# A change to a kernel

A Trainium2 kernel in raw Bass. Each change is traced through the code before it is run; then its result is given, and at the end why.

## The inputs

From the reference program:

~~~python
D_MODEL = 1024
BATCH = 1
SEQ = 256
DEPTH = 2
N_MIXERS = 2
N_META = 16
N_HEADS = 16
QK_NOPE_DIM = 64
QK_ROPE_DIM = 32
QK_HEAD_DIM = QK_NOPE_DIM + QK_ROPE_DIM
V_HEAD_DIM = 64
Q_LORA_RANK = 384
KV_LORA_RANK = 256
ROPE_THETA = 10000.0
Q_BLOCK = 128
POOL_WINDOWS = (2, 4, 8, 16)
N_POOL_GROUPS = len(POOL_WINDOWS)
POOL_GROUP_DIM = D_MODEL // N_POOL_GROUPS
D_FF = 2816
CONV_WIDTH = 3
NORM_EPS = 1e-6
N_MLA_LAYERS = len(range(0, DEPTH, N_MIXERS))
N_POOL_LAYERS = DEPTH - N_MLA_LAYERS
DEPTH_2 = 1
GLA_HEADS = 4
GLA_DK = 64
GLA_DV = 128
GLA_QK_DIM = GLA_HEADS * GLA_DK
GLA_V_DIM = GLA_HEADS * GLA_DV
GATE_RANK = 16
GATE_NORMALIZER = 16.0
CHUNK = 64
CONV_DIM = 512
IN_SPLITS = (GLA_QK_DIM, GLA_QK_DIM, GLA_V_DIM, GLA_V_DIM, GATE_RANK, CONV_DIM, CONV_DIM, CONV_DIM)
IN_DIM = sum(IN_SPLITS)
MIX_DIM = GLA_V_DIM + CONV_DIM
FFN_HIDDEN = int(math.ceil(8 * D_MODEL / 3 / 256) * 256)
PLE_DIM = 256
_drawn_inputs = setup_inputs
def setup_inputs(seed=0):
    out = dict(first_inputs(seed))
    for name, value in second_inputs(seed + 1).items():
        if name != "x":
            out[name + "_2"] = value
    return out
def setup_inputs(seed=0):
    import zlib
    import numpy as np
    out = dict(_drawn_inputs(seed))
    spreads = {}
    factors = {'ffn_conv_b': 4.541, 'b_gate_2': 7.221, 'gn_g_2': 7.096, 'ln2_g_2': 3.187, 'ln3_g_2': 8.0}
    for name, (base, spread) in spreads.items():
        noise = np.random.default_rng([zlib.crc32(name.encode()), seed]).standard_normal(out[name].shape)
        drawn = base * np.exp(spread * noise) if base else spread * noise
        out[name] = __import__('jax').numpy.asarray(drawn.astype(out[name].dtype))
    for name, factor in factors.items():
        out[name] = (out[name] * factor).astype(out[name].dtype)
    return out
~~~

## The kernel

This version passes the check below. Parts that the changes do not touch are left out, as marked.

~~~python
from contextlib import ExitStack
import numpy as np
import concourse.bass as bass
from concourse import mybir
F32 = mybir.dt.float32
F32R = mybir.dt.float32r
BF16 = mybir.dt.bfloat16
I32 = mybir.dt.int32
# ... lines 9 to 15 stand in the diff
DC = D // P
META, SEQ = 16, 256
T1 = META + SEQ
HISTORY = 2
FF = 2816
FC = FF // P
NH, NOPE, ROPE, VD = 16, 64, 32, 64
# ... lines 23 to 25 left out
QT = [(0, 96), (96, 96), (192, 80)]
# ... lines 27 to 32 left out
SCALE = float(NOPE + ROPE) ** -0.5
# ... lines 34 to 41 left out
SLOT = 24 * P
UV_BANKS = (6, 7, 4, 5, 6, 7)
UQN_BANKS = UK_BANKS = (5, 1, 2, 3, 4, 0, 5, 1)
UQR_BANKS = (2, 3, 4, 0)
UQN_PARTS = ((0, 1), (1, 3), (3, 5), (5, 8))
# ... lines 47 to 53 stand in the diff
def token_tiles(T):
    n = -(-T // P)
# ... lines 56 to 60 left out
SQUARES_IN_M = {"a0": T1, "f0": T1, "a1": T1, "f1": SEQ + HISTORY, "g": SEQ, "out": SEQ}
# ... lines 62 to 65 left out
    at = 0
# ... lines 67 to 89 left out
FIRST_UNIT, FIRST_BLOCK, UNITS, BLOCKS = {}, {}, [], []
for _name, _units, _tiles, _blocks, _eng in STREAM:
    FIRST_UNIT[_name], FIRST_BLOCK[_name] = len(UNITS), len(BLOCKS)
# ... lines 93 to 99 left out
        UNITS.append(dict(name=_name, u=_u, tiles=_tiles, first=len(BLOCKS) - _blocks, blocks=_blocks))
# ... lines 101 to 113 left out
    first = n
# ... lines 115 to 117 left out
def vector_cols(n):
    if not pool_share(n):
        return UNITS[n]["tiles"] * P
    return UNITS[n]["tiles"] * P // 3 if UNITS[n]["name"] == "uqn" else (3 * UNITS[n]["tiles"] // 4) * P
# ... lines 122 to 132 left out
    def step(self, name=None):
        self.n += 1
        if name is not None:
            self.marks[name] = (self.engine, self.n, self.label if self.i is not None else None)
        return self.sem, 1
    def now(self):
        return self.sem, self.n if self.i is None else self.i * self.stride + self.n
def program(nc, dram, marks, final):
    ctx = ExitStack()
    with ctx:
        def sb(name, shape, dt=F32, stack=None):
            return (stack or ctx).enter_context(nc.sbuf_tensor(name, shape, dt))
# ... lines 145 to 147 left out
        def done(name, i=None):
            engine, n, loop = marks.get(name, ("scalar", 1, None))
            stride = marks.get(("stride", engine, loop), 1)
            if final and name not in marks:
                raise KeyError(name)
            if isinstance(i, tuple):
                i, n = i[0], n - i[1] * stride
            return step_sems[engine], n if i is None else i * stride + n
        products = sem("products")
        high_parts, low_parts_v, low_parts_g = sem("high_parts"), sem("low_parts_v"), sem("low_parts_g")
        freed = {"v": sem("freed_v"), "a": sem("freed_a")}
        loaded = [sem("weights_loaded_0"), sem("weights_loaded_1")]
# ... lines 160 to 163 left out
        p_in = sem("p_in")
        p_weights_in = sem("p_weights_in")
# ... lines 166 to 168 left out
        raw = [sb(f"raw{s}", [P, SLOT]) for s in range(2)]
        wh = [sb(f"w_high{s}", [P, SLOT], F32R) for s in range(2)]
        wl = [sb(f"w_low{s}", [P, SLOT], F32R) for s in range(2)]
# ... lines 172 to 174 left out
        h = sb("h", [P, DC, T1])
        m = sb("m", [P, DC, T1])
# ... lines 177 to 183 stand in the diff
        over = sb("mean_weights", [P, len(MEAN_OF)])
# ... lines 185 to 190 left out
        cv = sb("conv_out", [P, 2, T1])
        xf = sb("x_full", [P, T1])
        p_products = sb("p_products", [P, DC, SEQ])
        mla = ExitStack()
        Q = sb("q_heads", [P, NH, T1], stack=mla)
# ... lines 196 to 198 left out
        xh = sb("x_high", [P, FC, T1], F32R)
        xl = sb("x_low", [P, FC, T1], F32R)
# ... lines 201 to 211 left out
        rc = sb("row_inv", [96, 3, 3], stack=att)
        Pp = sb("probs", [96, 3, 560], stack=att)
        mask_b = sb("causal_bf16", [96, 96], BF16, stack=att)
        ident_b = sb("ident_bf16", [96, 96], BF16, stack=att)
# ... lines 216 to 224 stand in the diff
        pre = sb("gla_pre", [P, 512])
        suf = sb("gla_suf", [P, 512])
        eq = sb("gla_exp_pre", [P, 512])
# ... lines 228 to 236 left out
        bank = [ctx.enter_context(nc.psum_tensor(f"bank{b}", [P, 512], F32)) for b in range(8)]
# ... lines 238 to 242 left out
        def whole(n):
            return p_raw
        def pcol(name, j=0, n=1):
            return par[:, bass.ds(PCOLS[name] + j, n)]
# ... lines 247 to 253 stand in the diff
        def first_pieces():
            w = UNITS[0]["tiles"] * P // PIECES
            return [slice(p * w, (p + 1) * w) for p in range(PIECES)]
        @block.sync
        def _(sp):
            sp.dma_start(par[:, 0:DC], dram["par"][:, 0:DC]).then_inc(gains_in, 16)
            for p, cols in enumerate(first_pieces()):
                sp.dma_start(h[:, 2 * p:2 * p + 2, :], dram["h0"][:, 2 * p:2 * p + 2, :]).then_inc(h_in[p], 16)
                sp.dma_start(first_weights[:, cols], dram["w_dq"][0, :, cols])\
                    .then_inc(loaded[0] if p == PIECES - 1 else pieces_in[p], 16)
            sp.dma_start(ident[:, :], dram["ident"]).then_inc(ident_in, 16)
# ... lines 265 to 276 left out
            for name, units, tiles, _, _ in STREAM:
                n0, cols, src = FIRST_UNIT[name], tiles * P, dram["w_" + name]
# ... lines 279 to 308 left out
                else:
# ... lines 310 to 313 left out
                    with sp.Fori(0, (units - apart) // 2) as i:
                        for k in range(apart, apart + 2):
                            n = 2 * i + (n0 + k)
                            slot_free(n, pool_share(n0 + k - 2))
                            sp.dma_start(raw[(n0 + k) % 2][:, 0:cols], src[2 * i + k, :, :])\
                                .then_inc(loaded[(n0 + k) % 2], 16)
                if name == "down0":
                    sp.wait_ge(*done("att out 7 low"))
                    sp.dma_start(wm[:, :, :], dram["window_means"]).then_inc(tables_in, 16)
                    sp.dma_start(p_raw, dram["w_pproj"][0, :, :]).then_inc(p_weights_in, 16)
                    sp.wait_ge(*done(f"x full 0 {FC}"))
# ... lines 325 to 330 stand in the diff
            for c in range(0, DC - 2, 2):
                sp.wait_ge(*done(f"final {c + 1}"))
                sp.dma_start(dram["out"][:, c:c + 2, :], m[:, c:c + 2, 0:SEQ]).then_inc(out_written, 16)
            sp.wait_ge(*done(f"final {DC - 2}"))
            sp.dma_start(dram["out"][:, DC - 2, :], m[:, DC - 2, 0:SEQ]).then_inc(out_written, 16)
            sp.wait_ge(out_written, 16 * (DC // 2 + 1))
        def first_half(n):
            return vector_cols(n) // P // 2 * P
# ... lines 339 to 351 left out
        def _(pe):
            S = Steps("tensor", step_sems["tensor"], marks)
            def parts_ready(n, i=None):
                at = n + 1 if i is None else 2 * i + (n + 1)
                pe.wait_ge(high_parts, at)
                pe.wait_ge(low_parts_v, at)
                if pool_share(n):
                    pe.wait_ge(low_parts_g, at)
            def bank_free(b, i=None, stride=0):
                before = BLOCKS[b]["before"]
                if before is not None:
                    x = BLOCKS[before]
                    pe.wait_ge(freed[x["eng"]], x["freed"] if i is None else i * stride + x["freed"])
            def three(out, hi, lo, rhi, rlo, start, stop):
                nc.tensor.matmul(out, hi, rhi, start=start, stop=False)
                nc.tensor.matmul(out, hi, rlo, start=False, stop=False)
                return nc.tensor.matmul(out, lo, rhi, start=False, stop=stop)
            def weights(n, j):
                return wh[n % 2][:, j * P:(j + 1) * P], wl[n % 2][:, j * P:(j + 1) * P]
            def unit(n, T, xs, chunk_ready=None, middle=None, i=None, order=None, first_low=None, between={}):
# ... lines 372 to 379 left out
                for at, k in enumerate(order or range(kc)):
# ... lines 381 to 390 left out
                    if low_ready is not None:
                        for b in range(nb):
                            hi, lo = weights(n, k * nb + b)
# ... lines 394 to 396 left out
                    for b in range(nb):
                        hi, lo = weights(n, k * nb + b)
# ... lines 399 to 404 left out
            def whole_unit(n, T, h_ready):
                U = UNITS[n]
# ... lines 407 to 410 left out
                for k in range(kc):
                    h_ready(k)
                    for b in range(nb):
                        tile = slice((k * nb + b) * P, (k * nb + b + 1) * P)
# ... lines 415 to 420 stand in the diff
                parts_ready(n)
                bank_free(b)
                for _ in range(times):
                    nc.tensor.matmul(bank[BLOCKS[b]["bank"]][:, 0:T1], whole(n)[:, 0:P], whole(n)[:, 0:T1], start=True, stop=True)
            def blocks_in_turn(n, T, operands, kc, first_low=None, first=0, middle=None, between={}):
                U = UNITS[n]
                if first_low is not None:
                    pe.wait_ge(*done(first_low))
                for b in range(U["blocks"]):
# ... lines 430 to 434 left out
                    for k in range(kc):
                        hi, lo = weights(n, k * U["blocks"] + b)
# ... lines 437 to 471 left out
            def norm_rows(name, outs, first=0, signal=None):
                pe.wait_ge(*done(f"{name} inverse"))
                w = norm_height(name)
                for c, out in enumerate(outs):
                    unit_rows = ident if name in BY_SQRT else row_ident
                    last = nc.tensor.matmul(out, ny[0:w, first + c:first + c + 1].to_broadcast([w, P]),
                                            unit_rows[0:w, 0:out.shape[1]], start=True, stop=True)
                last.then_inc(*S.step(signal or f"{name} rows"))
            def keep_busy(n, times):
                b, at = UNITS[n]["first"], first_half(n)
                parts_ready(n)
                bank_free(b)
                for _ in range(times):
                    nc.tensor.matmul(bank[BLOCKS[b]["bank"]][:, 0:T1], wh[n % 2][:, at:at + P], wh[n % 2][:, at:at + T1],
                                     start=True, stop=True)
# ... lines 487 to 489 left out
            def keep_busy_early(n):
                b = UNITS[n]["first"]
                bank_free(b)
                for _ in range(2):
                    nc.tensor.matmul(bank[BLOCKS[b]["bank"]][:, 0:P], ones[:, :], ones[:, :], start=True, stop=True)
            def token_rows(b, n, at=0):
                return [bank[b][:, at + t0:at + t0 + w] for t0, w in token_tiles(n)]
            def latent_rows(b, at=0):
                return [bank[b][:, at + t0:at + t0 + n] for t0, n in TILES]
            def u_ready(name):
                def wait(c):
                    i, k = (c // 2, c % 2) if name == "e" and c < DC - 2 else (None, c)
                    pe.wait_ge(*done(f"{name} u high {k}", i))
                    pe.wait_ge(*done(f"{name} u low {k}", i))
                return wait
            def high_then_low(name):
                return (lambda c: pe.wait_ge(*done(f"{name} u high {c}")),
# ... lines 507 to 521 stand in the diff
                    for k in range(2):
                        unit(n0 + 2 + k, T, us, i=i)
            def ffn_down(l, T):
# ... lines 525 to 532 left out
                with pe.Fori(0, (DC - 2 - ahead) // 2) as i:
                    for k in range(2):
                        unit(n0 + 2 + k, T, (xh, xl), i=i)
                if l < 2:
                    name, n = f"fpost{l}", -(-T // P)
# ... lines 538 to 546 stand in the diff
            pe.wait_ge(*done("constants"))
            n = FIRST_UNIT["dq"]
# ... lines 549 to 699 left out
            last_sums("post0", len(TILES))
            keep_busy_whole(FIRST_UNIT["up0"], 1)
            norm_rows("post0", token_rows(R_BANK, T1))
            keep_busy_whole(FIRST_UNIT["up0"], 2)
# ... lines 704 to 710 stand in the diff
            def pooled(c, tiles, low):
                half, at = c // 4, slice(c * 256, c * 256 + 256)
                for t in tiles:
                    t0, nt_ = QT[t]
# ... lines 715 to 728 left out
                    if c % 4 == 3:
                        last.then_inc(products, 1)
# ... lines 731 to 735 left out
            high_ready, low_ready = high_then_low("a1")
            for c in range(DC):
                tiles = range(len(QT) - c // 4)
                if c < DC // 2:
# ... lines 740 to 745 stand in the diff
                pooled(c, tiles, True)
            pe.wait_ge(*done(f"a1 acc {DC - 3}"))
            nc.tensor.matmul(bank[NORM_BANK][:, 0:len(QT)], eps_w[:, :], ones[:, 0:len(QT)], start=True, stop=False,
                             skip_group_check=True)
            tile_sums(None, acc[:, 0, :])
            for c in (DC - 2, DC - 1):
                pe.wait_ge(*done(f"a1 sq {c}"))
                last = tile_sums(c, m[:, c, :], c == DC - 1)
            last.then_inc(*S.step("a1 sums"))
# ... lines 755 to 758 left out
            for c in range(DC):
                g, z = c // 2, first + c // 4 * len(QT)
                for b in range(z, z + len(QT)) if c % 4 == 0 else ():
                    pe.wait_ge(freed[BLOCKS[b]["eng"]], BLOCKS[b]["freed"])
                b = first + 2 * len(QT) + c
                bank_free(b)
                for t, (t0, nt_) in enumerate(QT):
                    last = nc.tensor.matmul(bank[BLOCKS[b]["bank"]][:, t0:t0 + WIN_COLS[t]],
                                            pz[0:nt_, t, c * P:(c + 1) * P],
# ... lines 768 to 799 stand in the diff
            keep_busy(FIRST_UNIT["gin_a"], 11)
            def level(l):
                if l == DIAGONAL:
                    pe.wait_ge(freed["v"], BLOCKS[FIRST_BLOCK["gin_k"] + 1]["freed"])
# ... lines 804 to 906 left out
        def _(act):
            S = Steps("scalar", step_sems["scalar"], marks)
            def high(n, i=None, first=None, middle=None):
                cols, U = UNITS[n]["tiles"] * P, UNITS[n]
                at = 16 * (n // 2 + 1)
                act.wait_ge(loaded[n % 2], at if i is None else 16 * i + at)
                if n >= 2:
                    at = through(n - 2)
                    act.wait_ge(products, at if i is None else i * 2 * UNITS[n - 2]["blocks"] + at)
                split = first_half(n) if first else 0
                if first:
                    nc.scalar.activation(wh[n % 2][:, 0:split], raw[n % 2][:, 0:split], ACT.Copy).then_inc(*S.step(first))
                if middle:
                    middle()
                nc.scalar.activation(wh[n % 2][:, split:cols], raw[n % 2][:, split:cols], ACT.Copy).then_inc(high_parts, 1)
# ... lines 922 to 931 left out
            def square(name, c, src, T, sem_and_1, k=None, i=None):
                if name in SQUARES_IN_M:
                    nc.scalar.activation(m[:, c, 0:T], src, ACT.Square).then_inc(*sem_and_1)
                    return
                if i is not None and name != "e":
                    act.wait_ge(*done(f"{name} acc {k}", (i, 1)))
                elif i is not None:
                    pass
                elif c >= 2 and name in LOOPED:
                    act.wait_ge(*done(f"{name} acc {c % 2}", (DC - 4) // 2))
                elif c >= 2:
                    act.wait_ge(*done(f"{name} acc {c - 2}"))
                nc.scalar.activation(sq[:, (c if k is None else k) % 2, 0:T], src, ACT.Square).then_inc(*sem_and_1)
            def rms(name, n):
                act.wait_ge(*done(f"{name} sums"))
                w = norm_height(name)
                nc.scalar.activation(nt[0:w, 0:n], bank[NORM_BANK][0:w, 0:n], ACT.Sqrt).then_inc(*S.step(f"{name} rms"))
            def load_table(func):
                nc.scalar.activation(warm[:, :], ident[:, 0:1], func).then_inc(*S.step())
            def u_high(name, c, T, t0, gain, k=None, i=None):
                label = c if k is None else k
                if i is not None:
                    act.wait_ge(*done(f"{name} acc {k}", (i, 1)))
                nc.scalar.activation(uh[:, c, 0:T], h[:, c, t0:t0 + T], ACT.Copy, scale=pcol(gain, c))\
                    .then_inc(*S.step(f"{name} u high {label}"))
                square(name, c, h[:, c, t0:t0 + T], T, S.step(f"{name} sq {label}"), k, i)
# ... lines 958 to 1003 left out
            def ffn_down(l):
# ... lines 1005 to 1012 left out
                for c in range(DC - 2, DC):
# ... lines 1014 to 1023 stand in the diff
                act.wait_ge(products, through(n - 2))
                for c in range(DC // 2):
                    cs = slice(c * 256, (c + 1) * 256)
                    nc.scalar.activation(pool_weights[:, cs], raw[n % 2][:, cs], ACT.Copy, scale=pcol("mix_pre1", c))\
                        .then_inc(*S.step())
                nc.scalar.activation(wh[n % 2][:, at:2 * at], raw[n % 2][:, at:2 * at], ACT.Copy).then_inc(high_parts, 1)
# ... lines 1030 to 1043 left out
            cols = first_pieces()[PIECES - 1]
# ... lines 1045 to 1095 left out
            for s in range(NH + 4):
# ... lines 1097 to 1107 left out
                if s < NH:
                    act.wait_ge(*done(f"neg max {s}"))
                    X, Y = bank[s % 2], bank[2 + s % 2]
                    for t, src in enumerate((X[0:96, 0:96], X[0:96, 96:288], Y[0:80, 0:T1])):
                        nq, at, w = QT[t][1], (0, 96, 288)[t], src.shape[1]
                        step = S.step(f"exp {s}")
                        nc.scalar.activation(Pp[0:nq, s % 3, at:at + w], src, ACT.Exp, bias=nb[0:nq, s % 2, t:t + 1],
                                             scale=SCALE, accum_out=sm[0:nq, s % 3, t:t + 1]).then_inc(*step)
# ... lines 1116 to 1133 left out
            for c in range(DC):
                act.wait_ge(*done(f"f0 h {c}"))
                u_high("f0", c, T1, 0, "ffn_pre0")
# ... lines 1137 to 1156 stand in the diff
                b, nt_ = FIRST_BLOCK["pool"] + half * len(QT) + t, QT[t][1]
                block_done(b)
                nc.scalar.activation(pz[0:nt_, t, half * 512:(half + 1) * 512], bank[BLOCKS[b]["bank"]][0:nt_, :],
                                     ACT.Copy, scale=nr[0:nt_, t:t + 1]).then_inc(freed["a"], 1)
            n = FIRST_UNIT["pool"]
            for c in range(DC):
                b = FIRST_BLOCK["pool"] + 2 * len(QT) + c
                block_done(b)
                nc.scalar.activation(post1_square(c), bank[BLOCKS[b]["bank"]][:, 0:T1], ACT.Square,
# ... lines 1166 to 1181 stand in the diff
            for c in range(DC):
                act.wait_ge(*done(f"g h {c}"))
                u_high("g", c, T, META, "ln1")
# ... lines 1185 to 1300 left out
        def _(dve):
# ... lines 1302 to 1317 left out
            def u_low(name, c, T, t0, gain, k=None, i=None):
                label = c if k is None else k
                dve.wait_ge(*done(f"{name} u high {label}", i))
                nc.vector.scalar_tensor_tensor(ul[:, c, 0:T], h[:, c, t0:t0 + T], pcol(gain, c),
                                               uh[:, c, 0:T].bitcast(F32), ALU.mult, ALU.subtract)\
                    .then_inc(*S.step(f"{name} u low {label}"))
# ... lines 1324 to 1358 left out
            def tiles_of(T):
                return -(-T // P)
# ... lines 1361 to 1366 left out
                nc.vector.tensor_tensor(out, bank[BLOCKS[b]["bank"]][:, 0:T], rows[:, 0:T], ALU.mult)\
# ... lines 1368 to 1370 left out
            def add_post(name, nxt, gain, T, t0, unit):
                Tm = SEQ if name == "fpost1" else T1
                norm(name, tiles_of(Tm))
                dve.wait_ge(*done(f"{name} rows"))
                spare = 3 * (unit % 2) + 2
                normed = bank[NORM_BANK][:, 64:64 + Tm], bank[spare][:, 0:Tm]
                def scale(c):
                    nc.vector.tensor_tensor(normed[c % 2], m[:, c, 0:Tm], bank[R_BANK][:, 0:Tm], ALU.mult)\
                        .then_inc(*S.step(f"{name} normed {c}"))
                scale(0)
                for c in range(DC + 1):
                    if c == 1:
                        u_low(nxt, 0, T, t0, gain)
                    if c < DC:
                        dve.wait_ge(*done(f"{name} normed {c}"))
                        nc.vector.tensor_tensor(h[:, c, T1 - Tm:T1], h[:, c, T1 - Tm:T1], normed[c % 2], ALU.add)\
                            .then_inc(*S.step(f"{nxt} h {c}"))
                    if c + 1 < DC:
                        scale(c + 1)
                    if c > 1:
                        u_low(nxt, c - 1, T, t0, gain)
                half, cols, at = first_half(unit), vector_cols(unit), unit % 2
                dve.wait_ge(high_parts, unit + 1)
                def low_half(cs, signal):
                    nc.vector.tensor_tensor(wl[at][:, cs], raw[at][:, cs], wh[at][:, cs].bitcast(F32), ALU.subtract)\
                        .then_inc(*signal)
                low_half(slice(0, half), S.step(f"{nxt} next low"))
                low_half(slice(half, cols), (low_parts_v, 1))
            def ffn_up(l, T, conv, name, skip=0):
                n0, T_in = FIRST_UNIT[f"up{l}"], T + skip
                def first_in():
# ... lines 1402 to 1408 stand in the diff
                    low(n0 + 2, None, f"first high {l} 0")
                    keep_rows(name, T_in)
# ... lines 1411 to 1422 left out
                def turn(j, place, before):
                    k, i = place
# ... lines 1425 to 1431 stand in the diff
                        if before is not None:
                            x_full(place, before)
# ... lines 1434 to 1459 left out
            def ffn_down_lows(l):
# ... lines 1461 to 1463 left out
                        low(n0 + k + 2, i)
# ... lines 1465 to 1470 stand in the diff
                                        ALU.subtract).then_inc(low_parts_v, 1)
# ... lines 1472 to 1478 left out
            nc.vector.memset(sq[:, :, :], 0.0).then_inc(*S.step())
# ... lines 1480 to 1498 left out
            norm("a0", tiles_of(T1))
# ... lines 1500 to 1573 left out
                    nc.vector.tensor_tensor(m[:, 4 * hf + q4, :], bank[BLOCKS[b]["bank"]][:, 0:T1], rope[:, hf, :],
                                            ALU.mult).then_inc(*signal)
# ... lines 1576 to 1580 left out
                nc.vector.tensor_copy(V[0:nq, t, half * 512:(half + 1) * 512], bank[BLOCKS[b]["bank"]][0:nq, :])\
# ... lines 1582 to 1643 left out
            norm("post0", tiles_of(T1))
# ... lines 1645 to 1668 left out
            norm("f0", tiles_of(T1))
# ... lines 1670 to 1676 left out
            norm("fpost0", tiles_of(T1))
            dve.wait_ge(*done("fpost0 rows"))
            n = FIRST_UNIT["down0"] + DC + 1
            normed = bank[NORM_BANK][:, 64:64 + T1], bank[3 * (n % 2) + 2][:, 0:T1], xf[:, 0:T1]
# ... lines 1681 to 1685 left out
            def add_fpost0(c):
                dve.wait_ge(*done(f"fpost0 normed {c}"))
                nc.vector.tensor_tensor(h[:, c, :], h[:, c, :], normed[c % 3], ALU.add).then_inc(*S.step(f"a1 h {c}"))
# ... lines 1689 to 1691 left out
            for c in range(1, DC):
                if c + 1 < DC:
                    scale_fpost0(c + 1)
                add_fpost0(c)
# ... lines 1696 to 1711 stand in the diff
                b, nt_ = FIRST_BLOCK["pool"] + half * len(QT) + t, QT[t][1]
# ... lines 1713 to 1730 stand in the diff
            add_post("fpost1", "g", "ln1", T, META, FIRST_UNIT["down1"] + DC + 1)
            norm("g", tiles_of(T))
# ... lines 1733 to 1737 left out
                nc.vector.scalar_tensor_tensor(gq[:, pair * T:(pair + 1) * T], bank[BLOCKS[b + 1 + pair]["bank"]][:, 0:T],
                                               float(GDK) ** -0.5, rows[:, 0:T], ALU.mult, ALU.mult)\
# ... lines 1740 to 1875 left out
                nc.vector.tensor_tensor(h[:, c, META:T1], h[:, c, META:T1], bank[BLOCKS[b]["bank"]][:, 0:T], ALU.add)\
# ... lines 1877 to 1935 left out
        def _(pool):
            S = Steps("pool", step_sems["pool"], marks)
            def low(n, i=None):
# ... lines 1939 to 1941 left out
                pool.wait_ge(high_parts, n + 1 if i is None else 2 * i + (n + 1))
                nc.gpsimd.tensor_tensor(wl[n % 2][:, at], raw[n % 2][:, at], wh[n % 2][:, at].bitcast(F32),
                                        ALU.subtract).then_inc(low_parts_g, pool_counts(n))
            def clear(after, start=EPS_SHARE):
                pool.wait_ge(*done(f"{after} sums"))
                nc.gpsimd.memset(acc[:, 0, 0:T1], start).then_inc(*S.step())
# ... lines 1948 to 1954 stand in the diff
                x = m[:, c, 0:T] if name in SQUARES_IN_M else post1_square(c) if name == "post1" else sq[:, label % 2, 0:T]
                nc.gpsimd.tensor_tensor(acc[:, a, 0:T], acc[:, a, 0:T], x, ALU.add).then_inc(*step)
# ... lines 1957 to 1996 left out
            clear("f0")
            down(0, T1)
# ... lines 1999 to 2007 stand in the diff
            low(FIRST_UNIT["pool"] + 2)
            clear("post1")
# ... lines 2010 to 2069 left out
    cols = []
# ... lines 2071 to 2118 left out
        for i, (t0, n) in enumerate(TT):
# ... lines 2120 to 2126 left out
def kernel(**inputs):
# ... lines 2128 to 2131 left out
    for final in (False, True):
        nc = bacc.Bacc("TRN2", target_bir_lowering=False, num_devices=1)
        dram = {name: nc.dram_tensor(f"{name}_dram", a.shape, mybir.dt.from_np(a.dtype), kind="ExternalInput").ap()
                for name, a in arrays.items()}
        dram["out"] = nc.dram_tensor("out_dram", (P, DC, SEQ), F32, kind="ExternalOutput").ap()
# ... lines 2137 to 2140 left out
~~~

## The check

Each version is built for the chip and then run in the instruction-level simulator with its race detector on. The run must end, and the outputs must be finite and agree with the reference within bounds. A version can fail by a data race, a semaphore race, a deadlock, NaN or inf, wrong values, a read of memory that it has not written, or a refusal by the build. The simulator fills memory that was never written with NaN and refuses most reads of bytes that still belong to an earlier tile. The race detector takes semaphore waits and drains, with what follows from them, as order. Queue order serves between TensorE's matmuls and transposes, except in the row-tile case below; on another engine it does not order a compute instruction's write after an earlier compute instruction's read, whatever the distance. It also counts as data races, when nothing orders them, two engines on one PSUM bank and 32-partition quadrant, reads included; two matmuls from different row tiles of one tiling mode into one bank and quadrant; and two Pool instructions in which different Q7 cores both read or both write the same 16 partitions, the cores being counted from each operand's start partition. A wait on an engine's compute instruction covers its earlier compute instructions. Most reads of SBUF or PSUM bytes last written under another tensor's name are refused, padding included.

## Change 1, to the kernel above

~~~diff
--- before.py
+++ after.py
@@ -9,7 +9,7 @@
 ALU = mybir.AluOpType
 ACT = mybir.ActivationFunctionType
 AX = mybir.AxisListType.X
-BY_SQRT = ("a0", "cq", "ck", "a1", "post0", "f0", "fpost0", "post1", "fpost1", "out")
+BY_SQRT = ("a0", "cq", "ck", "a1", "post0", "f0", "fpost0", "post1", "f1", "fpost1", "out")
 LOOPED = ("e", "fpost0", "fpost1")
 P = 128
 D = 1024
@@ -47,7 +47,7 @@
 BANKS = {"uv": UV_BANKS, "uk": UK_BANKS, "uqn": UQN_BANKS, "uqr": UQR_BANKS}
 WO_BANKS = ((0, 2), (1, 3), (4, 5), (0, 2))
 NORM_BANK, R_BANK = 6, 7
-EMBEDDING_BANKS = (1, 2, 3, 4)
+EMBEDDING_BANKS = (1, 0, 2, 3)
 GUESS, GUESS_A, GUESS_B = 0x5F1FFFF9, 0.703952253, 2.38924456
 FACTOR = -GUESS_A * 3.0 / 8.0
 PIECES = DC // 2
@@ -177,7 +177,7 @@
         uh = sb("u_high", [P, DC, T1], F32R)
         ul = sb("u_low", [P, DC, T1], F32R)
         acc = sb("acc", [P, 1, 3 * P])
-        sq = sb("sq", [P, 2, 3 * P])
+        sq = sb("sq", [P, 2, T1])
         rows = sb("r_rows", [P, T1])
         nt = sb("norm_t", [P, 8])
         eps_w = sb("eps_weights", [P, P])
@@ -216,9 +216,15 @@
         PT = sb("probs_t", [96, 2, 528], stack=att)
         att.close()
         pl = ExitStack()
+        pp = ExitStack()
+        p_first_high = sb("p_first_weights_high", [P, DC * P], F32R, stack=pp)
+        p_first_low = sb("p_first_weights_low", [P, DC * P], F32R, stack=pp)
+        pp.close()
         pz = sb("pool_z", [P, 3, D], stack=pl)
         wm = sb("window_means", [P, 4, WIN], stack=pl)
         pool_sq = sb("pool_squares", [P, DC, T1], stack=pl)
+        p_h = sb("p_high", [P, 2, SEQ], F32R, stack=pl)
+        p_l = sb("p_low", [P, 2, SEQ], F32R, stack=pl)
         pl.close()
         gq = sb("gla_q", [P, 512])
         gk = sb("gla_k", [P, 512])
@@ -247,7 +253,11 @@
         flat = lambda t: t.rearrange("p a t -> p (a t)")
         pool_weights = flat(pool_sq[:, :, :])
         first_weights, first_u = flat(K[:, :, :]), Q[:, 0:DC, :]
-        p_raw, p_wh, p_wl = flat(p_products[:, :, :]), flat(xh[:, 10:18, :]), flat(xl[:, 10:18, :])
+        p_raw, f1_weights = flat(p_products[:, :, :]), flat(Q[:, 0:DC // 2, :])
+        p_wh = p_first_high[:, :], flat(uh[:, 0:DC // 2, :])[:, 0:DC * P]
+        p_wl = p_first_low[:, :], flat(ul[:, 0:DC // 2, :])[:, 0:DC * P]
+        by_blocks = lambda t: t.rearrange("p (k c) -> p k c", k=2)
+        p_raws = [by_blocks(p_raw)[:, :, half * DC // 2 * P:(half + 1) * DC // 2 * P] for half in range(2)]
         block = ctx.enter_context(nc.Block())
         def through(n):
             return UNITS[n]["first"] + UNITS[n]["blocks"]
@@ -325,6 +335,7 @@
                     sp.dma_start(cv[:, :, 0:SEQ], dram["p_t"]).then_inc(p_in, 16)
                 if name == "down1":
                     sp.wait_ge(*done("post1 sums"))
+                    sp.wait_ge(*done("p block 3"))
                     sp.dma_start(lmask[:, :, :], dram["lmask"]).then_inc(tables_in, 16)
                     for half in range(2):
                         sp.dma_start(wgu[64 * half:64 * half + 16, :], dram["wgu"]).then_inc(tables_in, 16)
@@ -415,6 +426,27 @@
                         last = nc.tensor.matmul(bank[BLOCKS[U["first"] + b]["bank"]][:, 0:T], whole(n)[:, tile], h[:, k, 0:T],
                                                 start=k == 0, stop=k == kc - 1)
                         if k == kc - 1:
+                            last.then_inc(products, 1)
+            def half_whole_unit(n, T, t0):
+                U, ready = UNITS[n], high_then_low("f1")
+                parts_ready(n)
+                for b in range(2):
+                    bank_free(U["first"] + b)
+                for k in range(DC):
+                    if k < DC // 2:
+                        pe.wait_ge(*done(f"f1 h {k}"))
+                    else:
+                        ready[0](k)
+                        ready[1](k)
+                    for b in range(2):
+                        out = bank[BLOCKS[U["first"] + b]["bank"]][:, 0:T]
+                        if k < DC // 2:
+                            tile = slice((k * 2 + b) * P, (k * 2 + b + 1) * P)
+                            nc.tensor.matmul(out, f1_weights[:, tile], h[:, k, t0:t0 + T], start=k == 0, stop=False)
+                            continue
+                        hi, lo = weights(n, k * 2 + b)
+                        last = three(out, hi, lo, uh[:, k, 0:T], ul[:, k, 0:T], False, k == DC - 1)
+                        if k == DC - 1:
                             last.then_inc(products, 1)
             def keep_busy_whole(n, times):
                 b = UNITS[n]["first"]
@@ -507,15 +539,34 @@
                         lambda c: pe.wait_ge(*done(f"{name} u low {c}")))
             def squares(a, n):
                 return [acc[:, a, t0:t0 + w] for t0, w in token_tiles(n)]
+            def p_block(b):
+                if b == 0:
+                    for k in range(2):
+                        pe.wait_ge(*done(f"p weights low {k}"))
+                        pe.wait_ge(*done(f"p low {k}"))
+                if b == 2:
+                    x = BLOCKS[FIRST_BLOCK["down0"] + DC - 1]
+                    pe.wait_ge(freed[x["eng"]], x["freed"])
+                if b in (4, 6):
+                    pe.wait_ge(freed["v"], BLOCKS[through(FIRST_UNIT["pool"]) - 5 + b // 2]["freed"])
+                at = b % 2 * SEQ
+                out = bank[EMBEDDING_BANKS[b // 2]][:, at:at + SEQ]
+                for k in range(2):
+                    half, at = b // 4, (k * DC // 2 + b % 4) * P
+                    last = three(out, p_wh[half][:, at:at + P], p_wl[half][:, at:at + P], p_h[:, k, :], p_l[:, k, :], k == 0, k == 1)
+                if b % 2 == 1:
+                    last.then_inc(*S.step(f"p block {b // 2}"))
             def ffn_up(l, T, sums_name):
                 n0 = FIRST_UNIT[f"up{l}"]
                 us = (uh, ul)
                 if l == 0:
                     whole_unit(n0, T, lambda k: pe.wait_ge(*done(f"f0 h {k}")))
+                elif l == 1:
+                    half_whole_unit(n0, T, META - HISTORY)
                 else:
                     unit(n0, T, us, high_then_low(sums_name))
                 norm_sums(sums_name, f"{sums_name} acc {DC - 2}", squares(0, T), True)
-                unit(n0 + 1, T, us, p_products_kept if l == 1 else u_ready("f0") if l == 0 else None, None if l == 2 else lambda: norm_rows(sums_name, token_rows(R_BANK, T)),
+                unit(n0 + 1, T, us, second_unit_ready if l == 1 else u_ready("f0") if l == 0 else None, None if l == 2 else lambda: norm_rows(sums_name, token_rows(R_BANK, T)),
                      first_low=f"{sums_name} next low",
                      between={DC - 2: lambda: norm_rows(sums_name, token_rows(R_BANK, T))} if l == 2 else {})
                 with pe.Fori(0, (FC - 2) // 2) as i:
@@ -538,9 +589,15 @@
                     unit(n0 + DC - 2, T, (xh, xl))
                     unit(n0 + DC - 1, T, (xh, xl), None,
                          lambda: norm_sums(name, (f"{name} acc 1", (DC - 4) // 2), squares(0, T), True, late=(DC - 2,)))
-                    keep_busy_early(n0 + DC)
+                    if l == 0:
+                        p_block(0)
+                    else:
+                        keep_busy_early(n0 + DC)
                     last_sums(name, n)
-                    keep_busy(n0 + DC, 4)
+                    if l == 0:
+                        p_block(1)
+                    else:
+                        keep_busy(n0 + DC, 4)
             pe.wait_ge(*done("ones"))
             for _ in range(9):
                 nc.tensor.matmul(bank[R_BANK][:, 0:P], ones[:, :], ones[:, :], start=True, stop=True)
@@ -704,7 +761,8 @@
             ffn_up(0, T1, "f0")
             ffn_down(0, T1)
             norm_rows("fpost0", token_rows(R_BANK, T1))
-            keep_busy(FIRST_UNIT["pool"], 6)
+            p_block(2)
+            p_block(3)
             n = FIRST_UNIT["pool"]
             first = UNITS[n]["first"]
             parts_ready(n)
@@ -740,6 +798,9 @@
                     pe.wait_ge(*done(f"a1 h {c}"))
                     pooled(c, tiles, False)
                     continue
+                if c == DC // 2:
+                    for i in range(2):
+                        pe.wait_ge(*done(f"p products {i}"))
                 high_ready(c)
                 pooled(c, tiles, False)
                 low_ready(c)
@@ -768,32 +829,17 @@
                                             wm[0:nt_, g, WIN_AT[t]:WIN_AT[t] + WIN_COLS[t]],
                                             start=t == 0, stop=t == len(QT) - 1, skip_group_check=True)
                 last.then_inc(products, 1)
-            def p_block(b):
-                if b == 0:
-                    pe.wait_ge(*done("p weights low 0"))
-                    pe.wait_ge(*done("p weights low 1"))
-                    for k in range(2):
-                        pe.wait_ge(*done(f"p low {k}"))
-                if b % 2 == 0:
-                    pe.wait_ge(freed["v"], BLOCKS[through(FIRST_UNIT["pool"]) - 4 + b // 2]["freed"])
-                at = b % 2 * SEQ
-                out = bank[EMBEDDING_BANKS[b // 2]][:, at:at + SEQ]
-                for k in range(2):
-                    tile = slice((k * DC + b) * P, (k * DC + b + 1) * P)
-                    last = three(out, p_wh[:, tile], p_wl[:, tile], xh[:, 8 + k, 0:SEQ], xl[:, 8 + k, 0:SEQ], k == 0, k == 1)
-                if b % 2 == 1:
-                    last.then_inc(*S.step(f"p block {b // 2}"))
-            p_block(0)
-            p_block(1)
+            p_block(4)
+            p_block(5)
             norm_sums("post1", f"post1 acc {DC - 3}", squares(0, T1), True, late=(DC - 2, DC - 1))
-            p_block(2)
+            p_block(6)
             norm_rows("post1", token_rows(R_BANK, T1))
-            for b in range(3, DC):
-                p_block(b)
-            pe.wait_ge(*done("p products 0"))
-            def p_products_kept(k):
+            p_block(7)
+            def second_unit_ready(k):
                 if k == 0:
                     pe.wait_ge(*done("p products 3"))
+                if k < DC // 2:
+                    u_ready("f1")(k)
             ffn_up(1, SEQ + HISTORY, "f1")
             ffn_down(1, SEQ)
             norm_rows("fpost1", token_rows(R_BANK, SEQ))
@@ -1014,10 +1060,27 @@
                     post(f"fpost{l}", c, n0 + c, b0 + c, f"ffn_post{l}")
                     if c == DC - 1:
                         rms(f"fpost{l}", 3 if l == 0 else 2)
-                    if l == 0 and c == DC - 2:
+                    if l > 0:
+                        high(n0 + c + 2)
+                    elif c == DC - 2:
+                        p_in_parts()
                         pool_weights_in()
-                    else:
-                        high(n0 + c + 2)
+            def p_in_parts():
+                act.wait_ge(p_weights_in, 16)
+                for half in range(2):
+                    nc.scalar.activation(by_blocks(p_wh[half]), p_raws[half], ACT.Copy).then_inc(*S.step(f"p weights high {half}"))
+                act.wait_ge(p_in, 16)
+                for k in range(2):
+                    nc.scalar.activation(p_h[:, k, :], cv[:, k, 0:SEQ], ACT.Copy).then_inc(*S.step(f"p high {k}"))
+            def f1_weights_in():
+                n, at = FIRST_UNIT["up1"], first_half(FIRST_UNIT["up1"])
+                act.wait_ge(loaded[n % 2], 16 * (n // 2 + 1))
+                act.wait_ge(products, through(n - 2))
+                for c in range(DC // 2):
+                    cs = slice(c * 2 * P, (c + 1) * 2 * P)
+                    nc.scalar.activation(f1_weights[:, cs], raw[n % 2][:, cs], ACT.Copy, scale=pcol("ffn_pre1", c))\
+                        .then_inc(*S.step())
+                nc.scalar.activation(wh[n % 2][:, at:2 * at], raw[n % 2][:, at:2 * at], ACT.Copy).then_inc(high_parts, 1)
             def pool_weights_in():
                 n, at = FIRST_UNIT["pool"], first_half(FIRST_UNIT["pool"])
                 act.wait_ge(loaded[n % 2], 16 * (n // 2 + 1))
@@ -1137,20 +1200,19 @@
             rms("f0", 3)
             ffn_up(0, T1, True)
             ffn_down(0)
+            def keep_p_products(i):
+                act.wait_ge(*done(f"p block {i}"))
+                nc.scalar.activation(flat(p_products[:, 2 * i:2 * i + 2, :]), bank[EMBEDDING_BANKS[i]][:, :], ACT.Copy)\
+                    .then_inc(*S.step(f"p products {i}"))
             for c in range(DC):
                 act.wait_ge(*done(f"a1 h {c}"))
                 if c < DC // 2:
                     square("a1", c, h[:, c, :], T1, S.step(f"a1 sq {c}"))
                 else:
                     u_high("a1", c, T1, 0, "mix_pre1")
-                if c in (4, 5):
-                    if c == 4:
-                        act.wait_ge(p_in, 16)
-                    nc.scalar.activation(xh[:, 4 + c, 0:SEQ], cv[:, c - 4, 0:SEQ], ACT.Copy).then_inc(*S.step(f"p high {c - 4}"))
-            act.wait_ge(p_weights_in, 16)
-            for half in range(2):
-                cs = slice(half * DC * P, (half + 1) * DC * P)
-                nc.scalar.activation(p_wh[:, cs], p_raw[:, cs], ACT.Copy).then_inc(*S.step(f"p weights high {half}"))
+                if c in (1, 2):
+                    keep_p_products(c - 1)
+            f1_weights_in()
             rms("a1", 3)
             act.wait_ge(*done("a1 1/rms"))
             for half, t in ((0, 0), (0, 2), (1, 1)):
@@ -1166,16 +1228,20 @@
                                      scale=pcol("pool_scale", c)).then_inc(*S.step(f"post1 sq {c}"))
             rms("post1", 3)
             high(n + 2)
-            def keep_p_products(i):
-                act.wait_ge(*done(f"p block {i}"))
-                nc.scalar.activation(flat(p_products[:, 2 * i:2 * i + 2, :]), bank[EMBEDDING_BANKS[i]][:, :], ACT.Copy)\
-                    .then_inc(*S.step(f"p products {i}"))
-            keep_p_products(0)
+            keep_p_products(2)
+            T_in, t0 = SEQ + HISTORY, META - HISTORY
             for c in range(DC):
                 act.wait_ge(*done(f"f1 h {c}"))
-                u_high("f1", c, SEQ + HISTORY, META - HISTORY, "ffn_pre1")
-                if c in (2, 4, 6):
-                    keep_p_products(c // 2)
+                if c < DC // 2:
+                    square("f1", c, h[:, c, t0:t0 + T_in], T_in, S.step(f"f1 sq {c}"))
+                else:
+                    u_high("f1", c, T_in, t0, "ffn_pre1")
+                if c == 2:
+                    keep_p_products(3)
+            for c in range(DC // 2):
+                nc.scalar.activation(uh[:, c, 0:T_in], h[:, c, t0:t0 + T_in], ACT.Copy, scale=pcol("ffn_pre1", c))\
+                    .then_inc(*S.step(f"f1 u high {c}"))
+            rms("f1", 3)
             ffn_up(1, SEQ, True, HISTORY)
             ffn_down(1)
             T = SEQ
@@ -1402,7 +1468,7 @@
                     b = UNITS[n0]["first"]
                     for hf in range(2):
                         scaled(ur[:, hf, 2:2 + T_in], b + hf, (freed["v"], 1), T_in)
-                if l == 0:
+                if l < 2:
                     low(n0 + 2, None, f"first high {l} 0", lambda: (keep_rows(name, T_in), first_in()))
                 else:
                     norm(name, tiles_of(T_in))
@@ -1425,7 +1491,7 @@
                     n = n0 + (j if i is None else 2 + int(k[1]))
                     b = UNITS[n]["first"]
                     dve.wait_ge(*S.now())
-                    if l > 0 or k != 0:
+                    if l > 1 or k != 0:
                         scaled(ur[:, 0, 2:2 + T_in], b, (freed["v"], 1), T_in, i, 4)
                         scaled(ur[:, 1, 2:2 + T_in], b + 1, (freed["v"], 1), T_in, i, 4)
                     if conv:
@@ -1465,6 +1531,14 @@
                 if l > 0:
                     low(n0 + DC)
                     return
+                for half in range(2):
+                    dve.wait_ge(*done(f"p weights high {half}"))
+                    nc.vector.tensor_tensor(by_blocks(p_wl[half]), p_raws[half], by_blocks(p_wh[half]).bitcast(F32), ALU.subtract)\
+                        .then_inc(*S.step(f"p weights low {half}"))
+                for k in range(2):
+                    dve.wait_ge(*done(f"p high {k}"))
+                    nc.vector.tensor_tensor(p_l[:, k, :], cv[:, k, 0:SEQ], p_h[:, k, :].bitcast(F32), ALU.subtract)\
+                        .then_inc(*S.step(f"p low {k}"))
                 n, at = n0 + DC, first_half(n0 + DC)
                 dve.wait_ge(high_parts, n + 1)
                 nc.vector.tensor_tensor(wl[n % 2][:, at:2 * at], raw[n % 2][:, at:2 * at], wh[n % 2][:, at:2 * at].bitcast(F32),
@@ -1696,16 +1770,6 @@
                 if c > DC // 2:
                     u_low("a1", c - 1, T1, 0, "mix_pre1")
             u_low("a1", DC - 1, T1, 0, "mix_pre1")
-            half, cols, at = first_half(n), vector_cols(n), n % 2
-            dve.wait_ge(high_parts, n + 1)
-            def next_low(cs, signal):
-                nc.vector.tensor_tensor(wl[at][:, cs], raw[at][:, cs], wh[at][:, cs].bitcast(F32), ALU.subtract)\
-                    .then_inc(*signal)
-            next_low(slice(0, half), S.step())
-            second_half = lambda: next_low(slice(half, cols), (low_parts_v, 1))
-            dve.wait_ge(*done("p weights high 0"))
-            nc.vector.tensor_tensor(p_wl[:, 0:DC * P], p_raw[:, 0:DC * P], p_wh[:, 0:DC * P].bitcast(F32), ALU.subtract)\
-                .then_inc(*S.step("p weights low 0"))
             norm("a1", len(QT))
             dve.wait_ge(*S.now())
             for half, t in ((0, 1), (1, 0), (1, 2)):
@@ -1713,18 +1777,49 @@
                 block_done(b)
                 nc.vector.tensor_scalar(pz[0:nt_, t, half * 512:(half + 1) * 512], bank[BLOCKS[b]["bank"]][0:nt_, :],
                                         nr[0:nt_, t:t + 1], None, ALU.mult).then_inc(freed["v"], 1)
-            for k in range(2):
-                dve.wait_ge(*done(f"p high {k}"))
-                nc.vector.tensor_tensor(xl[:, 8 + k, 0:SEQ], cv[:, k, 0:SEQ], xh[:, 8 + k, 0:SEQ].bitcast(F32),
-                                        ALU.subtract).then_inc(*S.step(f"p low {k}"))
             for c in range(DC):
                 b = FIRST_BLOCK["pool"] + 2 * len(QT) + c
                 dve.wait_ge(*done(f"post1 sq {c}"))
                 nc.vector.tensor_scalar(m[:, c, :], bank[BLOCKS[b]["bank"]][:, 0:T1], psg[:, c:c + 1], None, ALU.mult)\
                     .then_inc(freed["v"], 1)
-            second_half()
+            n = FIRST_UNIT["up1"]
+            at, half, cols = n % 2, first_half(n), vector_cols(n)
+            dve.wait_ge(high_parts, n + 1)
+            nc.vector.tensor_tensor(wl[at][:, half:cols], raw[at][:, half:cols], wh[at][:, half:cols].bitcast(F32), ALU.subtract)\
+                .then_inc(low_parts_v, 1)
             dve.wait_ge(freed["v"], BLOCKS[FIRST_BLOCK["pool"] + 2 * len(QT) + DC - 1]["freed"])
-            add_post("post1", "f1", "ffn_pre1", SEQ + HISTORY, META - HISTORY, FIRST_UNIT["pool"] + 2)
+            norm("post1", tiles_of(T1))
+            dve.wait_ge(*done("post1 rows"))
+            n = FIRST_UNIT["up1"] + 1
+            normed = bank[NORM_BANK][:, 64:64 + T1], bank[3 * (n % 2) + 2][:, 0:T1], xf[:, 0:T1]
+            T_in, t0 = SEQ + HISTORY, META - HISTORY
+            def scale_post1(c):
+                if c >= 3:
+                    dve.wait_ge(*done(f"f1 h {c - 3}"))
+                nc.vector.tensor_tensor(normed[c % 3], m[:, c, 0:T1], bank[R_BANK][:, 0:T1], ALU.mult)\
+                    .then_inc(*S.step(f"post1 normed {c}"))
+            def add_post1(c):
+                dve.wait_ge(*done(f"post1 normed {c}"))
+                nc.vector.tensor_tensor(h[:, c, :], h[:, c, :], normed[c % 3], ALU.add).then_inc(*S.step(f"f1 h {c}"))
+            scale_post1(0)
+            add_post1(0)
+            scale_post1(1)
+            for c in range(1, DC):
+                if c + 1 < DC:
+                    scale_post1(c + 1)
+                add_post1(c)
+                if c > DC // 2:
+                    u_low("f1", c - 1, T_in, t0, "ffn_pre1")
+            u_low("f1", DC - 1, T_in, t0, "ffn_pre1")
+            half, cols, at = first_half(n), vector_cols(n), n % 2
+            dve.wait_ge(high_parts, n + 1)
+            nc.vector.tensor_tensor(wl[at][:, 0:half], raw[at][:, 0:half], wh[at][:, 0:half].bitcast(F32), ALU.subtract)\
+                .then_inc(*S.step("f1 next low"))
+            for c in range(DC // 2):
+                u_low("f1", c, T_in, t0, "ffn_pre1")
+            norm("f1", tiles_of(T_in))
+            nc.vector.tensor_tensor(wl[at][:, half:cols], raw[at][:, half:cols], wh[at][:, half:cols].bitcast(F32), ALU.subtract)\
+                .then_inc(low_parts_v, 1)
             ffn_up(1, SEQ, True, "f1", HISTORY)
             ffn_down_lows(1)
             T = SEQ
@@ -1948,7 +2043,7 @@
             def add_square(name, c, T, ready, a=0, k=None):
                 label = c if k is None else k
                 pool.wait_ge(*ready)
-                if name in SQUARES_IN_M and name not in ("f0", "out") and (name != "a1" or c >= DC // 2):
+                if name in SQUARES_IN_M and name not in ("f0", "out") and (name not in ("a1", "f1") or c >= DC // 2):
                     pool.wait_ge(*done(f"{name} u low {c}"))
                 pool.wait_ge(*S.now())
                 step = S.step(f"{name} acc {label}")
@@ -1999,9 +2094,6 @@
             clear("fpost0", 0.0)
             for c in range(DC - 2):
                 add_square("a1", c, T1, done(f"a1 sq {c}"))
-            pool.wait_ge(*done("p weights high 1"))
-            nc.gpsimd.tensor_tensor(p_wl[:, DC * P:2 * DC * P], p_raw[:, DC * P:2 * DC * P],
-                                    p_wh[:, DC * P:2 * DC * P].bitcast(F32), ALU.subtract).then_inc(*S.step("p weights low 1"))
             clear("a1")
             for b in range(DC - 2):
                 add_square("post1", b, T1, done(f"post1 sq {b}"))
~~~

### Trace

1. The hunks in diff order.
- `BY_SQRT` gains "f1".
- `EMBEDDING_BANKS` becomes (1, 0, 2, 3).
- `sq` shrinks to T1 columns.
- New tensors are `p_first_high/low` (stack `pp`) and `p_h`, `p_l` (stack `pl`).
- Views: `f1_weights` lies in `Q`; the second half of the p weights lies in `uh`/`ul`.
- SP: one extra wait before `lmask`.
- PE: `half_whole_unit`; `p_block` moves earlier; `ffn_up(1)` gets `second_unit_ready`; two keep-busy calls become p blocks; `p products` waits move.
- ACT: `p_in_parts`, `f1_weights_in`, earlier `keep_p_products`, split f1 loop, `rms("f1")`.
- DVE: p lows in `ffn_down_lows(0)`, new up1 low, open-coded post1 with three normed buffers.
- Pool: the p low goes, and f1 squares for c<4 drop the `u low` wait.

2. `BY_SQRT`. ACT printed no `rms("f1")` before, so f1 used the other inverse. Now ACT calls `rms("f1", 3)`, DVE calls `norm("f1", ...)`, and `norm_rows` picks `ident`. T_in = 258 gives 3 tiles, matching the 3. These ends agree.

3. `sq`: can a padded tile read past 272 columns? Squares in `m` are T1 wide and pass through the same late sums, and R_BANK tiles cover exactly 0:T1. The tiles therefore end at T. `square` writes 0:T, at most 272. Closed on printed uses.

4. Views. `p_raws[half]` takes columns 512·half to 512·(half+1) of each of two 1024-column rows. `p_wh[half]` is 1024 wide, seen as [P,2,512]. For b=5, k=1 the tile is (4+1)·128 = 640, column 128 of row 1, which is raw block 5. For b=7, k=1: 896..1023. `uh[:, 0:4, :]` has 1088 columns, so 1024 fit and chunks 4..7 stay untouched. The maths is right.

5. Aliases. `p_first_*` takes 8192 B where `pz` takes 12288 B; `wm` begins past them, so its earlier DMA survives. `pz` is written after pool products, and PE reads `p_first_*` in blocks 0..3 before those matmuls. TensorE order plus that product wait covers it. `p_h`/`p_l` may lie under later GLA tensors; SP now waits `p block 3`, the last reader. The total cannot be formed: GLA lines are left out.

6. Early p chain. ACT at down0 c=6: waits `p_weights_in`, writes both highs, waits `p_in`, writes `p_h`. `uh` was last read by up0, whose products precede down0's waited blocks. DVE waits each `p weights high` and `p high`, then writes lows. PE block 0 waits `p weights low 0/1` and `p low 0/1`. Could this cycle? SP issues the p DMAs once down0's loads are issued, needing ACT's high of unit n0+7, made at c=5. ACT's post 7 follows `p_in_parts`, and PE has produced its block before p_block(0). No cycle shows.

7. Banks. The old waits pair the last four pool blocks with banks 1,2,3,4. New b=4 uses through−3, bank 2; b=6 uses through−2, bank 3. Both match. Blocks 0,1 use bank 1 and 2,3 use bank 0; b=2 waits for down0's last block. Does bank 1 need a wait? Down0's block table is omitted, but p_block(0) waits DVE work following ACT's `p high`, after ACT's post 6, so earlier ACT accesses are covered. The table's exact bank and releasing engine stay unprinted.

8. Do pool blocks hit banks 0 or 1 before `p products 0/1`? ACT keeps them at c=1 and 2; PE waits both at c=4, before half 1. The last four banks 1..4 suggest a six-bank rotation with half 0 in 3,4,5, though the table is left out.

9. Does post1's spare bank meet p blocks in bank 2? In the passing code add_post for unit pool+2 used `3*(unit%2)+2` while bank 2 held unread products until c=2; a spare of 2 would have destroyed them. So that unit is odd and the spare is 5. The new post1 also uses unit up1+1, bank 5. Bank 6 holds c=0,3,6 and xf c=2,5. For c≥3, `scale_post1` waits `f1 h {c-3}`, closing reuse. PE f1 sums wait `f1 acc 6`, after bank 6's last read in add 6.

10. `p_products` versus `p_raw`: `keep_p_products(0)` overwrites columns 0:512. It waits `p block 0`, after PE waited both lows, which waited both highs. All raw readers are done.

11. `f1_weights_in`: n=up1, n−2 is down0's last unit. `products >= through(n-2)` frees wh and any `xh` bytes under `Q`. Chunk c scales columns 256c..256c+255 by `ffn_pre1` c, matching tile (2k+b). The high copy is at:2·at; with 2048 vector columns that is 1024:2048, exactly k≥4. If Pool shared up1, at would be 768; `pool_share` is omitted and cannot be tested, although no Pool low of this unit is printed. DVE writes half:cols and raises `low_parts_v`; the sequence stays up1, then up1+1.

12. `half_whole_unit`: k=0 waits `f1 h 0` and reads fp32 h[14:272]; k=3 likewise; k=4 waits u high/low 4; k=7 stops and increments products twice overall. Start is only at k=0. A later x write over `Q` needs those products first.

13. f1 low chunks. ACT overwrites `uh[:, 0:4]` after `keep_p_products(3)` waited `p block 3`, the last reader of the second p half. DVE writes `ul[:, 0:4]` after `f1 u high c`, inheriting that. The second unit waits `f1 next low` and, for k<4, `u_ready("f1")`. Bank 3 is covered by `p products 3` at k=0.

14. Can norm deadlock? PE f1 sums need acc 6; Pool's c<4 adds no longer wait for u lows. ACT issues u highs 0..3 before rms; DVE lows 0..3 depend only on them; norm then waits rms. PE's sums precede unit two. No cycle. ACT's `m` square waits `f1 h c`, which follows DVE's scale read of `m`.

15. `l < 2` runs `first_in` inside the low and `l > 1` skips the duplicate scaling for k=0. One release per block remains, and norm runs outside, as `ffn_up` now expects.

16. No fault follows from the printed lines. The riskiest access is ACT's rewrite of `uh[:, 0:4]` holding p weights; `act.wait_ge(*done(f"p block {i}"))` with i=3 closes it. Remaining doubt is space, `pool_share(up1)` and down0's bank 1. The forecast is a pass.

Verdict before the run: it passes the check (chance of passing: 77 in 100).

### Result

The version passed the check. It also gave the right result on a Trainium2 chip.

## Why change 1 passed

A near version read memory that it had not written, or went out of bounds:

~~~text
RuntimeError: Attempt to read data for sbuf tensor window_means (id: 55) accessed memory that's potentially conflicting with
  - p_weights_low (line 144, 
~~~

From that version to this one (the hunks that bear on the fault; 2 others are left out):

~~~diff
--- before.py
+++ after.py
@@ -217,14 +217,14 @@
         att.close()
         pl = ExitStack()
+        pp = ExitStack()
+        p_first_high = sb("p_first_weights_high", [P, DC * P], F32R, stack=pp)
+        p_first_low = sb("p_first_weights_low", [P, DC * P], F32R, stack=pp)
+        pp.close()
         pz = sb("pool_z", [P, 3, D], stack=pl)
         wm = sb("window_means", [P, 4, WIN], stack=pl)
         pool_sq = sb("pool_squares", [P, DC, T1], stack=pl)
+        p_h = sb("p_high", [P, 2, SEQ], F32R, stack=pl)
+        p_l = sb("p_low", [P, 2, SEQ], F32R, stack=pl)
         pl.close()
-        pp = ExitStack()
-        p_wh = sb("p_weights_high", [P, 2 * DC * P], F32R, stack=pp)
-        p_wl = sb("p_weights_low", [P, 2 * DC * P], F32R, stack=pp)
-        p_h = sb("p_high", [P, 2, SEQ], F32R, stack=pp)
-        p_l = sb("p_low", [P, 2, SEQ], F32R, stack=pp)
-        pp.close()
         gq = sb("gla_q", [P, 512])
         gk = sb("gla_k", [P, 512])
@@ -255,4 +255,8 @@
         first_weights, first_u = flat(K[:, :, :]), Q[:, 0:DC, :]
         p_raw, f1_weights = flat(p_products[:, :, :]), flat(Q[:, 0:DC // 2, :])
+        p_wh = p_first_high[:, :], flat(uh[:, 0:DC // 2, :])[:, 0:DC * P]
+        p_wl = p_first_low[:, :], flat(ul[:, 0:DC // 2, :])[:, 0:DC * P]
+        by_blocks = lambda t: t.rearrange("p (k c) -> p k c", k=2)
+        p_raws = [by_blocks(p_raw)[:, :, half * DC // 2 * P:(half + 1) * DC // 2 * P] for half in range(2)]
         block = ctx.enter_context(nc.Block())
         def through(n):
@@ -548,6 +553,6 @@
                 out = bank[EMBEDDING_BANKS[b // 2]][:, at:at + SEQ]
                 for k in range(2):
-                    tile = slice((k * DC + b) * P, (k * DC + b + 1) * P)
-                    last = three(out, p_wh[:, tile], p_wl[:, tile], p_h[:, k, :], p_l[:, k, :], k == 0, k == 1)
+                    half, at = b // 4, (k * DC // 2 + b % 4) * P
+                    last = three(out, p_wh[half][:, at:at + P], p_wl[half][:, at:at + P], p_h[:, k, :], p_l[:, k, :], k == 0, k == 1)
                 if b % 2 == 1:
                     last.then_inc(*S.step(f"p block {b // 2}"))
@@ -1064,6 +1069,5 @@
                 act.wait_ge(p_weights_in, 16)
                 for half in range(2):
-                    cs = slice(half * DC * P, (half + 1) * DC * P)
-                    nc.scalar.activation(p_wh[:, cs], p_raw[:, cs], ACT.Copy).then_inc(*S.step(f"p weights high {half}"))
+                    nc.scalar.activation(by_blocks(p_wh[half]), p_raws[half], ACT.Copy).then_inc(*S.step(f"p weights high {half}"))
                 act.wait_ge(p_in, 16)
                 for k in range(2):
@@ -1529,7 +1533,6 @@
                     return
                 for half in range(2):
-                    cs = slice(half * DC * P, (half + 1) * DC * P)
                     dve.wait_ge(*done(f"p weights high {half}"))
-                    nc.vector.tensor_tensor(p_wl[:, cs], p_raw[:, cs], p_wh[:, cs].bitcast(F32), ALU.subtract)\
+                    nc.vector.tensor_tensor(by_blocks(p_wl[half]), p_raws[half], by_blocks(p_wh[half]).bitcast(F32), ALU.subtract)\
                         .then_inc(*S.step(f"p weights low {half}"))
                 for k in range(2):
~~~

The easiest place to break is the overlay of the p weights on the pooling tensors. `pp` is opened where `pl` begins, so its tensors start at the bytes of `pz`, which spans 3 · 1024 · 4 = 12288 B per partition; `wm` starts after it.

In the near version `p_wh` and `p_wl` were each `2 * DC * P` = 2048 columns, 8192 B. The low part therefore covered bytes 8192 to 16384 from that base and ran over `wm`. SP loads `window_means` during down0, and DVE writes the low parts later, in `ffn_down_lows(0)`. The pooling matmuls then read `wm[0:nt_, g, ...]` from bytes last written as `p_weights_low`, the pair that the message names.

Now `p_first_high` and `p_first_low` are `DC * P` = 1024 columns each, 8192 B together, wholly inside `pz`. The second half goes to `uh` and `ul`, whose first four chunks hold 4 · 272 = 1088 columns. The f1 values replace it only after `keep_p_products(3)` has waited for `p block 3`. The rule, that most reads of bytes last written under another tensor's name are refused, is the check's. The overwrite itself is real data loss by the code, though the near version's chip result is not run.

The trace in hindsight. Step 5 decided it: 8192 B against 12288 B, with `wm` past them. Step 13 closed the reuse of `uh` and `ul`.

Step 6 has one false claim, "needing ACT's high of unit n0+7". The loads use `slot_free(n, pool_share(n0 + k - 2))`, so the load of n0+7 looks back to n0+5. The absence of a cycle still stands. Step 1 miscounts: three keep-busy calls give way to p blocks, `keep_busy_early(n0 + DC)` and `keep_busy(n0 + DC, 4)` for `l == 0`, and `keep_busy(FIRST_UNIT["pool"], 6)`. Nothing later rests on that count.

Steps 7 and 8 rested on unprinted bank tables, step 11 on an omitted `pool_share`, and step 2 on omitted inverse code. The pass settles for the checker the open doubts on space, bank 1 and the up1 split. Step 16 named the `uh` rewrite as riskiest, while the near version failed at `wm`.

To carry over. When a new scoped tensor reuses the bytes of a closed stack, add up its extent in bytes against each older tensor there, and check that none loaded earlier and read later lies under it.
